# A change to a kernel

A Trainium2 kernel in Tile. Each change is traced through the code before it is run; then its result is given, and at the end why.

## The inputs

From the reference program:

~~~python
D_MODEL = 1024
BATCH = 1
SEQ = 2048
DEPTH = 1
N_ATTN_HEADS = 8
HEAD_DIM = 64
ATTN_WIDTH = N_ATTN_HEADS * HEAD_DIM
DILATED_PATTERNS = ((128, 1), (512, 4), (2048, 16))
SPAN = 128
MAX_DILATION = 16
PAD_MULT = MAX_DILATION * SPAN
LRU_WIDTH = D_MODEL // 2
N_LRU_BLOCKS = 8
LRU_BLOCK = LRU_WIDTH // N_LRU_BLOCKS
CONV_WIDTH = 4
LRU_C = 8.0
MIX_WIDTH = ATTN_WIDTH + LRU_WIDTH
IN_WIDTH = 3 * ATTN_WIDTH + 2 * LRU_WIDTH
D_FF = 4 * D_MODEL
NORM_EPS = 1e-6
kernel_name = "hybrid_dilated_attn_rglru_block"
_drawn_inputs = setup_inputs
def setup_inputs(seed: int = 0) -> dict:
    key = jax.random.key(seed)
    ks = jax.random.split(key, 20)
    f32 = jnp.float32
    def gain(k):
        return 1.0 + 0.05 * jax.random.normal(k, (DEPTH, D_MODEL), f32)
    u = jax.random.uniform(ks[10], (DEPTH, LRU_WIDTH), f32, 0.9, 0.999)
    a0 = u ** (1.0 / LRU_C)
    lru_lambda = jnp.log(a0) - jnp.log1p(-a0)
    return {
        "x": jax.random.normal(ks[0], (BATCH, SEQ, D_MODEL), f32),
        "mix_norm_pre": gain(ks[1]),
        "mix_norm_post": gain(ks[2]),
        "mlp_norm_pre": gain(ks[3]),
        "mlp_norm_post": gain(ks[4]),
        "w_in": jax.random.normal(ks[5], (DEPTH, D_MODEL, IN_WIDTH), f32) * D_MODEL ** -0.5,
        "conv_w": jax.random.normal(ks[6], (DEPTH, CONV_WIDTH, LRU_WIDTH), f32) * CONV_WIDTH ** -0.5,
        "conv_b": 0.01 * jax.random.normal(ks[7], (DEPTH, LRU_WIDTH), f32),
        "w_rgate": jax.random.normal(ks[8], (DEPTH, N_LRU_BLOCKS, LRU_BLOCK, LRU_BLOCK), f32) * LRU_BLOCK ** -0.5,
        "b_rgate": 0.01 * jax.random.normal(ks[9], (DEPTH, LRU_WIDTH), f32),
        "w_igate": jax.random.normal(ks[11], (DEPTH, N_LRU_BLOCKS, LRU_BLOCK, LRU_BLOCK), f32) * LRU_BLOCK ** -0.5,
        "b_igate": 0.01 * jax.random.normal(ks[12], (DEPTH, LRU_WIDTH), f32),
        "lru_lambda": lru_lambda,
        "w_out": jax.random.normal(ks[13], (DEPTH, MIX_WIDTH, D_MODEL), f32) * MIX_WIDTH ** -0.5,
        "w_ff_in": jax.random.normal(ks[14], (DEPTH, D_MODEL, D_FF), f32) * D_MODEL ** -0.5,
        "w_ff_out": jax.random.normal(ks[15], (DEPTH, D_FF, D_MODEL), f32) * D_FF ** -0.5,
    }
def setup_inputs(seed=0):
    import zlib
    import numpy as np
    out = dict(_drawn_inputs(seed))
    spreads = {}
    factors = {'b_rgate': 30.511, 'b_igate': 23.993}
    for name, (base, spread) in spreads.items():
        noise = np.random.default_rng([zlib.crc32(name.encode()), seed]).standard_normal(out[name].shape)
        drawn = base * np.exp(spread * noise) if base else spread * noise
        out[name] = __import__('jax').numpy.asarray(drawn.astype(out[name].dtype))
    for name, factor in factors.items():
        out[name] = (out[name] * factor).astype(out[name].dtype)
    return out
~~~

## The kernel

This version passes the check below. Parts that the changes do not touch are left out, as marked.

~~~python
import collections
import contextlib
import numpy as np
import concourse.bass as bass
import concourse.tile as tile
from concourse import mybir
F32 = mybir.dt.float32
F32R = mybir.dt.float32r
AF = mybir.ActivationFunctionType
ALU = mybir.AluOpType
PSUM = bass.MemoryType.PSUM
DRAM = bass.MemoryType.DRAM
P = 128
S = 2048
D = 1024
KT = D // P
TB = 512
NTB = S // TB
HD = 64
NP = 4
NQ = S // P
DFF = 4096
HT = 1024
FT = DFF // P
FC = 2
NC = 4
MR = P // NC
NBH = HT // TB
NQH = HT // P
SQ2PI = 0.7978845608028654
EPS = 1e-6
NEG = -1.0e30
def f32(ap):
    return ap.bitcast(F32)
def by_residue(ap):
    return ap.rearrange("p (c m) -> p c m", c=NC)
def in_time(ap):
    return ap.rearrange("p (m c) -> p c m", c=NC)
def split(nc, hi, lo, src, lo_eng=None):
    return (nc.scalar.copy(out=hi, in_=src),
            (lo_eng or nc.vector).tensor_tensor(out=lo, in0=src, in1=f32(hi), op=ALU.subtract))
def rsqrt_mean(nc, pool, ss, k, name, eps, e=None):
    v = e or nc.vector
    ms = pool.tile([P, k], F32, tag="rs_ms", bufs=2, name=f"ms_{name}")
    sd = pool.tile([P, k], F32, tag="rs_sd", bufs=2, name=f"sd_{name}")
    r0 = pool.tile([P, k], F32, tag="rs_r0", bufs=2, name=f"r0_{name}")
    t = pool.tile([P, k], F32, tag="rs_t", bufs=2, name=f"t_{name}")
    r = pool.tile([P, k], F32, tag="rs_r", bufs=4, name=f"r_{name}")
# ... lines 49 to 62 left out
def sumsq(nc, p, acc, src, name):
    junk = p.tile([P, src.shape[-1]], mybir.dt.bfloat16, tag="junk", bufs=1, name=f"junk_{name}")
    nc.scalar.activation(out=junk, in_=src, func=AF.Square, accum_out=acc)
class Project:
    def __init__(self, tc, p, pa, pl, bank, cst, scr, x, xT, g1, w_in):
        self.tc, self.nc, self.p, self.pa, self.bank, self.cst, self.scr = tc, tc.nc, p, pa, bank, cst, scr
        self.x, self.xT, self.w_in, self.pl, self.norm, self.ahead = x, xT, w_in, pl, {}, {}
        self.h, self.bc, self.lo = [None] * NBH, [None] * NBH, tc.nc.gpsimd
        self.g1 = p.tile([P, KT], F32, tag="g1", name="g1_sb")
        self.g1_d = g1
    def load_ahead(self, hf, ct):
        self.ahead[hf, ct] = self.load_w(hf, ct)
    def load_w(self, hf, ct, lo_eng=None, px=None):
        if (hf, ct) in self.ahead:
            return self.ahead.pop((hf, ct))
        nc, p = self.nc, px or self.p
        hi = p.tile([P, KT, P], F32R, tag="wH", bufs=4 if px else 2, name=f"wH{hf}_{ct}")
        lo = p.tile([P, KT, P], F32R, tag="wL", bufs=4 if px else 2, name=f"wL{hf}_{ct}")
        for half in range(2):
            k0 = half * (KT // 2)
            raw = (px or self.pa).tile([P, KT // 2, P], F32, tag="wraw", bufs=6 if px else 2, name=f"wraw{hf}_{ct}_{half}")
            nc.sync.dma_start(out=raw, in_=self.w_in[ct, :, k0:k0 + KT // 2, :])
            split(nc, hi[:, k0:k0 + KT // 2, :], lo[:, k0:k0 + KT // 2, :], raw, lo_eng=lo_eng or self.lo)
        return hi, lo
    def load_start(self, ct, px):
        nc, p = self.nc, px
        hi = p.tile([P, KT, P], F32R, tag="wH", bufs=4, name=f"wH0_{ct}")
        lo = p.tile([P, KT, P], F32R, tag="wL", bufs=4, name=f"wL0_{ct}")
        raws = [p.tile([P, KT // 2, P], F32, tag="wraw", bufs=6, name=f"wraw0_{ct}_{i}") for i in range(2)]
        jobs = list(START)
        def weights(k):
            while jobs and jobs[0][0] <= k:
                _, k0, k1 = jobs.pop(0)
                raw = raws[k0 // (KT // 2)][:, k0 % (KT // 2):k0 % (KT // 2) + k1 - k0, :]
                nc.sync.dma_start(out=raw, in_=self.w_in[ct, :, k0:k1, :])
                split(nc, hi[:, k0:k1, :], lo[:, k0:k1, :], raw)
        self.load_x(0, px, weights)
        return hi, lo
    def load_norm(self, tb, px=None):
# ... lines 102 to 105 left out
        ss = p.tile([P, 2, n], F32, tag="ss", bufs=2, name=f"ss{tb}")
        for j in range(n):
            for i in range(parts):
                if px:
                    t = px.tile([P, D], F32, tag="xn", bufs=4, name=f"xn{tb}_{j}")
                else:
                    t = self.pa.tile([P, TB], F32, tag="t512", bufs=3, name=f"xn{tb}_{j}_{i}")
# ... lines 113 to 117 left out
    def load_x(self, tb, px=None, also=None):
        nc, p = self.nc, self.p
        cs = slice(tb * TB, (tb + 1) * TB)
        row = []
        b = tb % NBH
        for k in range(KT):
            if k < KT - SH:
                raw = p.tile([P, TB], F32, tag=f"hL{b}_{k + SH}", bufs=1, name=f"xr{tb}_{k}")
            elif px and not b:
                raw = p.tile([P, TB], F32, tag=f"hL1_{k + SH - KT}", bufs=1, name=f"xr{tb}_{k}")
            elif px:
                raw = px.tile([P, TB], F32, tag="xl", bufs=2, name=f"xr{tb}_{k}")
            else:
                raw = self.pa.tile([P, TB], F32, tag="wraw", bufs=2, name=f"xr{tb}_{k}")
            nc.sync.dma_start(out=raw, in_=self.xT[k, :, cs])
            if tb == 0 and k == 0:
                nc.sync.dma_start(out=self.g1, in_=self.g1_d)
            hi = p.tile([P, TB], F32R, tag="hH", bufs=2 * KT, name=f"hH{tb}_{k}")
            lo = p.tile([P, TB], F32R, tag=f"hL{b}_{k}", bufs=1, name=f"hL{tb}_{k}")
            nc.scalar.activation(out=hi, in_=raw, func=AF.Identity, scale=self.g1[:, k:k + 1])
            nc.vector.scalar_tensor_tensor(out=lo, in0=raw, scalar=self.g1[:, k:k + 1], in1=f32(hi),
                                           op0=ALU.mult, op1=ALU.subtract)
            row.append((hi, lo))
            if also:
                also(k)
        self.h[tb % NBH] = row
    def spread_norm(self, tb):
        nc, p, r = self.nc, self.p, self.norm[tb]
        pbc = self.bank("X", f"pbc{tb}")
        for j in range(TB // P):
            dg = self.pa.tile([P, P], F32, tag="dg", bufs=2, name=f"dg{tb}_{j}")
            nc.vector.tensor_scalar(out=dg, in0=self.cst["ident"], scalar1=r[:, j:j + 1], scalar2=None, op0=ALU.mult)
            nc.tensor.matmul(pbc[:, j * P:(j + 1) * P], self.cst["ones"], dg, start=True, stop=True)
        bcast = p.tile([P, TB], F32, tag="bc", bufs=2, name=f"bc{tb}")
        nc.scalar.copy(out=bcast, in_=pbc)
        self.bc[tb % NBH] = bcast
    def product(self, hf, ct, w, b, tag="P"):
        hi, lo = w
        pe = self.nc.tensor
        z = self.bank(tag, f"z{hf}_{ct}_{b}")
        for k in range(KT):
            hh, hl = self.h[b][k]
            pe.matmul(z, hi[:, k, :], hh, start=(k == 0), stop=False)
            pe.matmul(z, hi[:, k, :], hl, start=False, stop=False)
            pe.matmul(z, lo[:, k, :], hh, start=False, stop=(k == KT - 1))
        return z
    def qkv(self, hf, pr):
        nc, p, scr = self.nc, self.p, self.scr
# ... lines 166 to 173 left out
        for kind, b in steps:
# ... lines 175 to 180 left out
                zn = self.pa.tile([P, TB], F32, tag="t512", bufs=3, name=f"zn{hf}_{ct}_{b}")
# ... lines 182 to 186 left out
                if kind < 2:
                    zh = self.pa.tile([P, TB], F32R, tag="zh", bufs=1, name=f"zh{hf}_{ct}_{b}")
                    zl = self.pa.tile([P, TB], F32R, tag="zl", bufs=1, name=f"zl{hf}_{ct}_{b}")
# ... lines 190 to 194 left out
                else:
# ... lines 196 to 199 left out
                    vs = self.pa.tile([P, TB // P, 2, 2, HD], F32R, tag="vst", bufs=1, name=f"vs{hf}_{ct}_{b}")
# ... lines 201 to 203 left out
    def recurrent_consts(self, conv_w, conv_b, w_r, b_r, w_i, b_i, lam):
        nc, p = self.nc, self.pl
        v, s, g = nc.vector, nc.scalar, nc.gpsimd
        self.cw = p.tile([P, 4, 4], F32, tag="cw", name="cw")
        nc.gpsimd.dma_start(out=self.cw, in_=conv_w)
        vec = self.vec = {}
        for nm, a in (("cb", conv_b), ("br", b_r), ("bi", b_i), ("lam", lam)):
            vec[nm] = p.tile([P, 4], F32, tag=f"vec_{nm}", name=f"vec_{nm}")
            nc.gpsimd.dma_start(out=vec[nm], in_=a)
        self.bd = {}
        for nm, a in (("r", w_r), ("i", w_i)):
            t = self.bd[nm] = p.tile([P, 4, P], F32, tag=f"bd_{nm}", name=f"bd_{nm}")
# ... lines 216 to 218 left out
        nl, ab, e, q, q2, hs = [p.tile([P, 4], F32, tag=f"sp{i}", name=f"sp{i}") for i in range(6)]
# ... lines 220 to 232 left out
        self.ncs = p.tile([P, 4], F32, tag="ncs", name="ncs")
        self.pcs = p.tile([P, 4], F32, tag="pcs", name="pcs")
# ... lines 235 to 238 left out
        self.tail = p.tile([P, 4, 3], F32, tag="tail", name="tail")
        v.memset(self.tail, 0.0)
        self.state = p.tile([P, 4], F32, tag="state", name="state")
        v.memset(self.state, 0.0)
    def recurrent(self, hf, cs, w=None, px=None):
        w = w or {k + c: self.load_w(hf, k + c, px=px) for c in cs for k in (12, 16)}
        for b in range(NBH):
            for c in cs:
                self.recurrent_block(hf, c, b, w[12 + c], w[16 + c], px)
    def recurrent_block(self, hf, c, b, wx, wg, px):
# ... lines 249 to 253 left out
        xr = p.tile([P, TB + 3], F32, tag="xr", bufs=1, name=f"xr{n}")
# ... lines 255 to 257 left out
        xc = p.tile([P, TB], F32, tag="xc", bufs=2 if p is self.pl else 1, name=f"xc{n}")
# ... lines 259 to 267 left out
        r = p.tile([P, TB], F32, tag="lr", bufs=1, name=f"r{n}")
        s.activation(out=r, in_=pr, func=AF.Tanh, scale=0.5, bias=vec["br"][:, c:c + 1])
        i = p.tile([P, TB], F32, tag="li", bufs=1, name=f"i{n}")
        s.activation(out=i, in_=pi, func=AF.Tanh, scale=0.5, bias=vec["bi"][:, c:c + 1])
        th = p.tile([P, TB], F32, tag="lt", bufs=1, name=f"th{n}")
        s.activation(out=th, in_=r, func=AF.Tanh, scale=self.pcs[:, c:c + 1], bias=self.pcs[:, c:c + 1])
        s.activation(out=r, in_=r, func=AF.Exp, scale=self.ncs[:, c:c + 1], bias=self.ncs[:, c:c + 1])
        a2 = p.tile([P, TB], F32, tag="la", bufs=1, name=f"a2{n}")
# ... lines 276 to 283 left out
        gr = p.tile([P, TB], F32, tag="gr", bufs=1, name=f"gr{n}")
        v.tensor_tensor(out=gr, in0=zg, in1=self.bc[b], op=ALU.mult)
        ge = p.tile([P, TB], F32, tag="ge", bufs=1, name=f"ge{n}")
# ... lines 287 to 294 left out
def scr_cols(t, b):
    return t[:, b * TB:(b + 1) * TB]
def twice(t):
    row, *rest = [list(x) for x in t.ap]
    return bass.AP(t.tensor, t.offset, [row, [0, 2], *rest])
def first_loads(nc, sh, scr):
    qs = sh.px.tile([P, HT], F32R, tag="w", bufs=WB, name="qs1_0")
    nc.sync.dma_start(out=f32(qs), in_=f32(scr["q"][1][0][0].rearrange("a c t -> c a t")))
    kh = sh.px.tile([P, 2 * HT], F32R, tag="r", bufs=RB, name="kh1_0")
    for x in range(2):
        nc.sync.dma_start(out=f32(kh[:, x * HT:(x + 1) * HT]), in_=f32(twice(scr["k"][x][0][0, 0])))
    return qs, kh
def attention(tc, p, bank, cst, scr, hf, mask_a_d, mask_b_d, pj, pw=None, px=None, first=None):
# ... lines 308 to 310 left out
    NK = (hf + 1) * HT
    NX = 2 * (hf + 1)
    mask_a = p.tile([P, 2 * P], F32, tag="mask_a", name=f"mask_a{hf}")
    nc.sync.dma_start(out=mask_a, in_=mask_a_d)
    mask_b = p.tile([P, NX * P], F32, tag="mask_b", name=f"mask_b{hf}")
    nc.sync.dma_start(out=mask_b, in_=mask_b_d[:, (4 - NX) * P:])
    def runs(t):
        return t.rearrange("p (i c n m) -> p i n c m", c=NC, n=4, m=MR)
    def transpose_split(blocks, dst_h, dst_l, name):
        t = bank("pT", f"pT{hf}_{name}")
        for i, blk in enumerate(blocks):
            pe.transpose(t[:, i * P:(i + 1) * P], blk, ident)
        split(nc, dst_h, dst_l, t[:, 0:len(blocks) * P])
    def across(t, i):
        a = t[:, (i - 1) * TB + 3 * MR:(i + 1) * TB]
        return bass.AP(a.tensor, a.offset, [list(a.ap[0]), [3 * P + MR, 2], [P, NC], [1, MR]])
    def probs(part, n):
        tags, bufs, n = (("thA", "tlA"), 1, n) if part == "A" else (("thB", "tlB"), 2, n)
        return [p.tile([P, (8 if hf else n) * P], F32R, tag=t, bufs=bufs, name=f"{t}{hf}") for t in tags]
    def fold(dst, o, pat, **kw):
        t = p.tile([HD, TB], F32, tag="fold", bufs=1, name="fold")
        s.copy(out=t, in_=o[HD:P, :])
        v.tensor_tensor(out=dst, in0=o[0:HD, :].rearrange(pat, **kw), in1=t.rearrange(pat, **kw), op=ALU.add)
# ... lines 334 to 338 left out
        def exps(parts=list(parts), cols=list(cols)):
            for j, (c0, w) in enumerate(parts):
                s.activation(out=sm[:, c0:c0 + w], in_=sm[:, c0:c0 + w], func=AF.Exp, scale=-1.0,
                             bias=st[:, 0, u, cols[j]:cols[j] + 1],
                             accum_out=st[:, 1, u, cols[j]:cols[j] + 1])
# ... lines 344 to 346 left out
    def head_loads(pr, u):
# ... lines 348 to 352 left out
        else:
            qs = pw.tile([P, HT], F32R, tag="w", bufs=WB, name=f"qs{n_}") if hf else p.tile([P, HT], F32R, tag="qs", bufs=2, name=f"qs{n_}")
        if given:
            kl = px.tile([P, NK], F32R, tag="r", bufs=RB, name=f"kl{n_}")
        elif px:
            kh, kl = [px.tile([P, NK], F32R, tag="r", bufs=4, name=f"k{x}{n_}") for x in "hl"]
        else:
            kh, kl = [p.tile([P, NK], F32R, tag=f"k{x}", bufs=2, name=f"k{x}{n_}") for x in "hl"]
        vb = p.tile([P, NX * NC, P], F32R, tag="vb", bufs=1 + hf, name=f"vb{n_}")
        qa = (pw or p).tile([P, HT], F32R, tag="w" if hf else "qa", bufs=WB if hf else 1, name=f"qa{n_}")
# ... lines 363 to 365 left out
        def by_runs():
            for i in range(NBH):
                v.tensor_copy(out=qa[:, i * TB:(i + 1) * TB].rearrange("p (n c m) -> p n c m", c=NC, m=MR), in_=runs(qs)[:, i])
# ... lines 369 to 385 left out
    def pair_loads(pr):
        n_ = f"{hf}_{pr}"
        st = {k: pj.tile([P, 2, 2, NQH], F32, tag=f"st{k}", bufs=2, name=f"st{k}{n_}") for k in "AB"}
        na = pj.tile([P, HT], F32, tag="na", bufs=1 + hf, name=f"na{n_}")
        nb = pj.tile([P, HT], F32, tag="nb", bufs=1 + hf, name=f"nb{n_}")
        return st, na, nb
    def values_a(pr):
        n_ = f"{hf}_{pr}"
        va = p.tile([P, NQH + hf, 2 * P], F32R, tag="va", bufs=1, name=f"va{n_}")
# ... lines 395 to 404 left out
    def units(pr):
        env = {}
        def pair_env():
            if not env:
                env["st"], env["na"], env["nb"] = pair_loads(pr)
                if not hf:
                    env["va"] = values_a(pr)
        def head(u):
            def get(rest=True):
                pair_env()
                if u not in env:
                    env["l", u] = head_loads(pr, u)
                    env[u] = next(env["l", u])
                for _ in env["l", u]:
                    if not rest:
                        break
                else:
                    if "va" not in env:
                        env["va"] = values_a(pr)
                return env[u]
            return get
        def part_a(u, b):
# ... lines 427 to 430 left out
            def scores(b2):
# ... lines 432 to 435 left out
                sm = p.tile([P, TB], F32, tag="sm", bufs=SMB[hf], name=f"sm{n_}_{n0}")
# ... lines 437 to 455 left out
            def turn(b2):
                if "p" not in loc:
                    loc["p"] = probs("A", 8)
                th, tl = loc["p"]
                sm, s0 = loc[b2]
                ts = slice(4 * b2 * P + s0, 4 * (b2 + 1) * P)
                transpose_split([sm[:, i:i + P] for i in range(s0, TB, P)], th[:, ts], tl[:, ts], f"{n_}_{b}_{b2}")
# ... lines 463 to 476 left out
        held = {}
        def part_b(u, c):
# ... lines 479 to 487 left out
            def scores(i):
# ... lines 489 to 491 left out
                if i == 0 or hf:
                    loc["s"] = (bank("S", f"SB{n_}_{c}_{i}"),
                                p.tile([P, TB], F32, tag="sm", bufs=SMB[hf], name=f"smB{n_}_{c}_{i}"))
# ... lines 495 to 506 left out
            def turn(k):
                if "p" not in loc:
                    loc["p"] = probs("B", 7 if hf else 3)
                th, tl = loc["p"]
                ts = slice(first[k], first[k] + len(groups[k]) * P)
                transpose_split([sms[i][0][:, sms[i][1] + x * P:sms[i][1] + (x + 1) * P] for x, i in groups[k]],
                                th[:, ts], tl[:, ts], f"B{n_}_{c}_{k}")
            def values():
# ... lines 515 to 528 left out
                if c % 2:
                    dst = env["nb"].rearrange("p (i c m) -> p c i m", c=NC, m=P)[row, c - 1:c + 1]
                    fold(dst, o, "p (c i m) -> p c i m", c=2, m=P)
            return [lambda i=i: scores(i) for i in range(2)], [lambda k=k: turn(k) for k in range(len(groups))], values
        todo = []
        for u in range(2):
            todo += [part_a(u, b) for b in range(NBH)] + [part_b(u, c) for c in range(NC)]
        def ending():
            return join(pr, env["st"], env["na"], env["nb"])
        return todo, ending, [head(u) for u in range(2)]
    def join(pr, st, na, nb):
        R = 2 * NQH
        dma = (g if hf else nc.sync).dma_start
        sas = [pj.tile([P, 4, 4, NC], F32, tag="sa", bufs=2, name=f"sa{hf}_{pr}_{k}") for k in range(2)]
# ... lines 543 to 548 left out
        for k, sa in enumerate(sas):
            for n in range(4):
                pe.matmul(pst[0:R, k * P + n * MR:k * P + (n + 1) * MR], sa[:, n].rearrange("p a c -> p (a c)"), cst["sel"][:, NC:],
                          start=True, stop=True)
            pe.transpose(pst[0:R, (2 + k) * P:(3 + k) * P], st["B"][:, k].rearrange("p u n -> p (u n)"), ident)
        yield
        mA, dA, mB, dB = [pst[0:R, i * P:(i + 1) * P] for i in range(4)]
        jt = pj.tile([P, TB], F32, tag="jt", bufs=1, name=f"jt{hf}_{pr}")
# ... lines 557 to 573 left out
        def weights(b):
            cc = (pw or p).tile([P, 2, TB], F32, tag="w" if hf else "co", bufs=WB if hf else 1, name=f"co{hf}_{pr}_{b}")
            for i in range(2):
                for u in range(2):
                    dma(out=cc[u * HD:(u + 1) * HD, i],
                        in_=scr["co"][hf][pr][i, u:u + 1, b * TB:(b + 1) * TB].partition_broadcast(HD))
            ccs.append(cc)
        amid = hf and pr < NP - 1
        e = v if hf else g
        for b in range(NBH):
            cs = slice(b * TB, (b + 1) * TB)
            if len(ccs) == b:
                yield
                weights(b)
                if hf and not amid:
                    weights(1)
                    yield True
                for _ in range(5 if amid else 0):
                    yield
# ... lines 593 to 601 left out
    def pair(pr):
        todo, ending, _ = units(pr)
        for scores, turn, values in todo:
            if len(turn) == 2:
                for f, t in zip(scores, turn):
                    f()
# ... lines 608 to 612 left out
        for _ in ending():
            pass
    return units if hf else pair
SMB = (3, 4)
WB = 5
RB = 4
GB = 6
SB = 4
BANKS = {"P": 2, "X": 1, "B": 2, "T": 2, "O": 1}
RINGS = {"A": "PPX", "C": "TTO"}
class Shared:
    def __init__(self, pg, bank):
        self.pg, self.bank = pg, bank
    def r(self, name, shape=(P, 4, TB)):
        return self.px.tile(list(shape), F32, tag="r", bufs=RB, name=name)
    def w(self, name, shape=(P, D)):
        return self.px.tile(list(shape), F32, tag="w", bufs=WB, name=name)
    def pair(self, name, shape):
        return [self.pg.tile(list(shape), F32R, tag=f"f{x}", bufs=GB, name=f"{name}{x}") for x in "HL"]
    def s(self, name, shape, dt=F32):
        return self.pg.tile(list(shape), dt, tag="s", bufs=SB, name=name)
def split_there(nc, hi, lo, lo_eng=None):
    split(nc, hi, lo, f32(lo), lo_eng)
def load_w_out(tc, p, w_out, hf, order, cst, between):
    nc = tc.nc
    wo = {}
    for k in reversed(order):
        wo[k] = [p.tile([P, D], F32R, tag=f"wo{x}{k}", name=f"wo{x}{hf}_{k}") for x in "HL"]
# ... lines 641 to 650 left out
class Norm:
    def __init__(self, nc, p, name, bufs=4):
        self.nc, self.st = nc, p.tile([P, 7], F32, tag="nm", bufs=bufs, name=f"nm_{name}")
        self.first, self.second = self.st[:, 0:1], self.st[:, 1:2]
    def half(self):
        e, st = self.nc.vector, self.st
        e.tensor_scalar(out=st[:, 2:3], in0=self.first, scalar1=1.0 / D, scalar2=EPS, op0=ALU.mult, op1=ALU.add)
        e.tensor_scalar(out=st[:, 3:4], in0=st[:, 2:3], scalar1=-0.5, scalar2=None, op0=ALU.mult)
    def full(self):
        v, st = self.nc.vector, self.st
        ss, c, h, r = self.second, st[:, 4:5], st[:, 5:6], st[:, 6:7]
        self.root = self.nc.scalar.activation(out=c, in_=ss, func=AF.Sqrt, scale=1.0 / D, bias=st[:, 2:3])
        v.tensor_scalar(out=h, in0=ss, scalar1=-0.5 / D, scalar2=st[:, 3:4], op0=ALU.mult, op1=ALU.add)
        v.reciprocal(out=c, in_=c)
        v.scalar_tensor_tensor(out=h, in0=c, scalar=h, in1=c, op0=ALU.mult, op1=ALU.mult)
        v.scalar_tensor_tensor(out=r, in0=h, scalar=1.5, in1=c, op0=ALU.add, op1=ALU.mult)
        return r
def mix_columns(nc, sh, scr, hf, order, t):
    mx = {}
    for g0 in range(0, KT, 4):
        n = f"{hf}_{t}_{g0}"
        hi, lo = sh.pair(f"m{n}", (P, 4, P))
        k0 = order[g0]
        sh.mixed = nc.sync.dma_start(out=f32(lo), in_=scr["mix"][hf][k0:k0 + 4, :, t * P:(t + 1) * P].rearrange("k p t -> p k t"))
        split_there(nc, hi, lo, nc.vector if hf and t == 0 else nc.gpsimd)
        for i, k in enumerate(order[g0:g0 + 4]):
            mx[k] = (hi[:, i, :], lo[:, i, :])
    return mx
class OutProj:
    def __init__(self, tc, sh, p, scr, hf, wo, order, x, g2, g3, late=None):
        self.nc, self.sh, self.p, self.scr, self.hf, self.wo, self.order, self.x = tc.nc, sh, p, scr, hf, wo, order, x
        self.tc, self.late = tc, late
        self.ahead = self.load(0)
        self.gb = []
        for n, src in (("2", g2), ("3", g3)):
            self.gb.append([sh.s(f"g{n}b{hf}_{i}", (P, TB)) for i in range(2)])
            for i, t in enumerate(self.gb[-1]):
                with tc.issue_after(late.ins) if late else contextlib.nullcontext():
                    self.nc.sync.dma_start(out=t, in_=src[:, i * TB:(i + 1) * TB].partition_broadcast(P))
    def product(self, t, i, mx):
        pe, order = self.nc.tensor, self.order
        o = self.sh.bank("AC"[i], f"m{self.hf}_{t}_{i}")
        ds = slice(i * TB, (i + 1) * TB)
        for k in order:
            (mh, ml), (wh, wl) = mx[k], self.wo[k]
            pe.matmul(o, mh, wh[:, ds], start=(k == order[0]), stop=False)
            pe.matmul(o, mh, wl[:, ds], start=False, stop=False)
            pe.matmul(o, ml, wh[:, ds], start=False, stop=(k == order[-1]))
        return o
    def load(self, t):
        tt = self.hf * NQH + t
        xt = self.sh.w(f"xt{tt}")
        with self.tc.issue_after(self.late.ins) if self.late else contextlib.nullcontext():
            self.nc.sync.dma_start(out=xt, in_=self.x[tt * P:(tt + 1) * P, :])
        return xt
    def finish(self, t, m):
        nc, sh = self.nc, self.sh
# ... lines 708 to 733 left out
LEFT = {1: "A11", 2: "A12", 3: "S4", 4: "A22", 5: "S1", 6: "S2", 7: "S3"}
RIGHT = {1: "B11", 2: "B21", 3: "B22", 4: "T4", 5: "T1", 6: "T2", 7: "T3"}
def sums_left(e, a11, a12, a21, a22, s1, s2, s3, s4):
    e(s1, a21, a22, ALU.add)
    e(s2, s1, a11, ALU.subtract)
    e(s3, a11, a21, ALU.subtract)
    e(s4, a12, s2, ALU.subtract)
def sums_right(e, b11, b12, b21, b22):
    e(b11, b12, b11, ALU.subtract)
    e(b12, b22, b12, ALU.subtract)
    e(b22, b22, b11, ALU.subtract)
    e(b21, b21, b22, ALU.subtract)
class Factors:
    EARLY, LATE = ("B11", "B21", "T3"), ("T2", "T4", "T1", "B22")
    def __init__(self, nc, sh, hf, pH):
        self.nc, self.sh, self.hf, self.H = nc, sh, hf, {}
        R = {k: sh.r(f"h2r{hf}_{k}", (P, KH, TB)) for k in ("12", "21", "11", "22")}
        self.R = [[R["11"], R["12"]], [R["21"], R["22"]]]
        self.tiles(pH, self.EARLY)
    def tiles(self, pH, names):
        for b in names:
            self.H[b] = [pH.tile([P, KH, TB], F32R, tag=f"h{x}{b}", name=f"h{x}{b}_{self.hf}") for x in "HL"]
    def split(self, b, src, cs, e=None):
        return split(self.nc, self.H[b][0][:, :, cs], self.H[b][1][:, :, cs], src[:, :, cs], lo_eng=e)
    def columns(self, ident, t, h2):
        nc, R = self.nc, self.R
# ... lines 760 to 773 left out
        if th == 0:
            self.split("B11", b11, cs)
            self.split("B21", b21, cs)
        else:
            self.done = self.split("T3", t3, cs)
            if c < 2:
                self.sums(g, cs)
    def sums(self, e, cs):
        (b11, t3), (b21, _) = self.R
        e.tensor_tensor(out=b11[:, :, cs], in0=t3[:, :, cs], in1=b11[:, :, cs], op=ALU.add)
        e.tensor_tensor(out=b21[:, :, cs], in0=b21[:, :, cs], in1=b11[:, :, cs], op=ALU.subtract)
    def late(self, b):
        (t2, _), (t4, b22) = self.R
        v = self.nc.vector
        for c in range(TB // P):
            cs = slice(c * P, (c + 1) * P)
            if b == "T2" and c > 1:
                self.sums(v, cs)
            if b == "T1":
                v.tensor_tensor(out=t2[:, :, cs], in0=b22[:, :, cs], in1=t2[:, :, cs], op=ALU.subtract)
            made = self.split(b, {"T2": t2, "T4": t4, "T1": t2, "B22": b22}[b], cs)
        return made
SCR = {m: i for i, m in enumerate((1, 2, 4, 5, 6, 7, 3))}
SCR_B = {5: 0, 7: 1, 4: 2, 6: 3}
AHEAD = {0: (1, 2, 7, 6, 5, 3, 4), 1: (1, 2, 7, 6, 5, 3, 4), 2: (1, 2)}
def early_factors(nc, sh, scr, w1, j):
    v, g = nc.vector, nc.gpsimd
    raw = [sh.s(f"er{j}_{i}", (P, KH, P)) for i in range(4)]
    a11, a12, a21, a22 = raw
    for i, t in enumerate(raw):
        nc.sync.dma_start(out=t, in_=w1[2 * j + i // 2][:, (i % 2) * KH:(i % 2 + 1) * KH])
    yield
    f = {}
    def made(m, src=None):
        if src is None:
            split_there(nc, *f[m])
        else:
            f[m] = sh.pair(f"e{j}_{m}", (P, KH, P))
            split(nc, *f[m], src)
        for d, t in zip(scr["f"][j, m], f[m]):
            g.dma_start(out=d, in_=f32(t).rearrange("p k t -> p (k t)"))
    def sub(m, x, y, op=ALU.subtract):
        f[m] = sh.pair(f"e{j}_{m}", (P, KH, P))
        v.tensor_tensor(out=f32(f[m][1]), in0=x, in1=y, op=op)
    sub(5, a21, a22, ALU.add)
    sub(7, a11, a21)
    sub(6, f32(f[5][1]), a11)
    v.tensor_tensor(out=a21, in0=a12, in1=f32(f[6][1]), op=ALU.subtract)
    made(7)
    yield
    made(6)
    made(5)
    yield
    for m, t in ((1, a11), (2, a12), (4, a22), (3, a21)):
        made(m, t)
        yield
def mlp_in(tc, sh, scr, hf, H, w1, w2, place):
    nc = tc.nc
    v, s, g, pe = nc.vector, nc.scalar, nc.gpsimd, nc.tensor
    def pair(j):
# ... lines 834 to 836 left out
        def load(f):
            if j < 2:
                return None, None
            t = sh.w(f"w1r{n}_{f}", (P, KT, P))
            nc.sync.dma_start(out=t, in_=w1[2 * j + f])
            return t[:, 0:KH], t[:, KH:KT]
        def factor(m, src):
            f[m] = sh.pair(f"f{n}_{m}", (P, KH, P))
            kept = [(scr["f"][j, m][i], f32(t).rearrange("p k t -> p (k t)")) for i, t in enumerate(f[m])] if m in AHEAD.get(j, ()) else []
            if kept and (hf or j < 2):
                for d, t in kept:
                    nc.sync.dma_start(out=t, in_=d)
                return
            split(nc, *f[m], src)
            for d, t in kept:
                g.dma_start(out=d, in_=t)
        def product(o, m, start):
            hi, lo = f[m]
            bh, bl = H[RIGHT[m]]
            for k in range(KH):
                pe.matmul(o, hi[:, k], bh[:, k], start=start and k == 0, stop=False, skip_group_check=True)
                pe.matmul(o, hi[:, k], bl[:, k], start=False, stop=False, skip_group_check=True)
                pe.matmul(o, lo[:, k], bh[:, k], start=False, stop=k == KH - 1, skip_group_check=True)
        def act(z, src):
            s.activation(out=z, in_=src, func=AF.Relu)
            s.activation(out=z, in_=z, func=AF.Square)
        def add(t, o):
            v.tensor_tensor(out=t, in0=o, in1=t, op=ALU.add)
# ... lines 865 to 867 left out
        a = sh.bank("A", f"za{n}")
        product(a, 1, True)
        yield
        factor(2, a12)
        b = sh.bank("C", f"zb{n}")
        product(b, 2, True)
        a21, a22 = load(1)
        yield
# ... lines 876 to 885 left out
        c = sh.bank("B", f"zc{n}")
        product(c, 7, True)
        yield
        if hf == 0 and j > 1:
# ... lines 890 to 914 left out
        A = place[0] if hf == 0 and j == NJ - 1 else sh.r(f"as{n}")
# ... lines 916 to 918 left out
        sh.stored = g.dma_start(out=scr["a"][hf][j][:, 3:7], in_=A)
# ... lines 920 to 922 left out
    def w2_sums(e, W):
        j = todo.pop(0)
        nc.sync.dma_start(out=W.rearrange("p (f a) d -> p f (a d)", f=2), in_=w2[2 * j:2 * j + 2].rearrange("f p d -> p f d"))
        with tc.issue_after(sh.made.ins):
            sums_right(lambda o, x, y, op: e.tensor_tensor(out=o, in0=x, in1=y, op=op), *[W[:, i] for i in range(4)])
        g.dma_start(out=scr["b"][j], in_=W)
    todo = list(range(NJ))
    return [pair(j) for j in range(NJ)]
def mlp_in_rest(pairs):
    for j in range(0, NJ, 2):
        both = pairs[j:j + 2]
        for i in TURNS[min(j // 2, 2)]:
            next(both[i])
        if j == NJ - 2:
            yield
        for x in both:
            next(x)
TURNS = [(0, 0, 1, 1), (1, 1, 0, 0, 1, 1, 0, 1, 0, 0, 1, 1), (0, 0, 1, 1, 0, 0, 1, 1, 0, 1, 0, 0, 1, 1)]
def mlp_out(tc, sh, p, cst, scr, hf, w2, g4, out, pl):
# ... lines 942 to 949 left out
    def factors(m, j):
        parts = load(m, j)
        for hi, lo in parts:
            split_there(nc, hi, lo)
        return [*parts[0], *parts[1]]
    def load(m, j):
        n = f"{hf}_{m}_{j}"
        i = m_at[m] * NJ + j
        at = (j + 4) % NJ if hf else (i + 3) % 4
        parts = []
        for x, src in (("a", scr["a"][hf][j][:, SCR[m]]),
                       ("b", scr["w2"][j][:, plain[m]] if m in plain else scr["b"][j][:, SCR_B[m]])):
            if not hf and i >= len(order) * NJ - 4:
                if x == "a":
                    t = sh.px.tile([P, 4, TB], F32R, tag="r", bufs=RB, name=f"r{n}")
                hi, lo = [t[:, 2 * (x == "b") + k] for k in range(2)]
            elif not hf and i < 4:
                t = pl.tile([P, D], F32R, tag=f"y{2 * i + (x == 'b')}", name=f"{x}{n}")
# ... lines 968 to 972 left out
            else:
                q = pl if at < EARLY7 else p
                hi, lo = [q.tile([P, TB], F32R, tag="e", bufs=4 * (EARLY7 - 4 if at < EARLY7 else NJ - EARLY7),
# ... lines 976 to 980 left out
    def product(o, t, j, fs, fresh):
        ah, al, bh, bl = fs
        ts = slice(t * P, (t + 1) * P)
        pe.matmul(o, ah[:, ts], bh, start=fresh and j == 0, stop=False, skip_group_check=True)
        pe.matmul(o, ah[:, ts], bl, start=False, stop=False, skip_group_check=True)
        pe.matmul(o, al[:, ts], bh, start=False, stop=j == NJ - 1, skip_group_check=True)
    def take(m, t, o):
        lo, hi = y[t], y[n4 + t]
        dst = {1: lo[:, left], 2: lo[:, left], 6: hi[:, left], 4: hi[:, left], 7: hi[:, right], 5: hi[:, right],
               3: lo[:, right]}[m]
        if m in (2, 4, 5 if hf else 7):
            v.tensor_tensor(out=dst, in0=o, in1=dst, op=ALU.add)
        else:
            s.copy(out=dst, in_=o)
    def gains():
        g4b.append(p.tile([P, D], F32, tag="g4b", name=f"g4b{hf}"))
        with tc.issue_after(cst["load"].ins):
            nc.sync.dma_start(out=g4b[0], in_=g4.partition_broadcast(P))
    def load_x2(tt):
        x2 = sh.w(f"x2e{tt}")
        with tc.issue_after(cst["load"].ins):
            nc.sync.dma_start(out=x2, in_=scr["x2"][tt])
        return x2
    def finish(t):
        tt = hf * NQH + t
        ss, c, h, r = [p.tile([P, 1], F32, tag=f"ss{k}", bufs=2, name=f"ss{k}{tt}") for k in range(4)]
# ... lines 1007 to 1027 left out
    def finish_left(t):
        tt = hf * NQH + t
        st = Norm(nc, p, f"y{tt}")
        x2 = load_x2(tt)
        sumsq(nc, p, st.first, y[t][:, left], f"y{tt}_0")
        st.half()
        g.tensor_tensor(out=y[t][:, left], in0=y[t][:, left], in1=g4b[0][:, left], op=ALU.mult)
        return st, x2
    def finish_right(t, o, st, x2):
        tt = hf * NQH + t
        sumsq(nc, p, st.second, o, f"y{tt}_1")
        v.tensor_tensor(out=y[t][:, right], in0=o, in1=g4b[0][:, right], op=ALU.mult)
        r = st.full()
        for ds in (left, right):
            v.scalar_tensor_tensor(out=y[t][:, ds], in0=y[t][:, ds], scalar=r, in1=x2[:, ds], op0=ALU.mult, op1=ALU.add)
            nc.sync.dma_start(out=out[tt // NC, tt % NC][:, ds], in_=y[t][:, ds])
    g4b, banks = [], {}
    if hf == 0:
        sets = [(m, j) for m in order for j in range(NJ)]
        made, jobs = {}, []
        def part(q):
            if q >= 4 * len(sets):
                return
            hi, lo = made[q // 4][q // 2 % 2]
            k = q % 2
            if k == 0:
                s.copy(out=hi, in_=f32(lo))
            else:
                v.tensor_tensor(out=lo, in0=f32(lo), in1=f32(hi), op=ALU.subtract)
# ... lines 1057 to 1061 left out
        for i, (m, j) in enumerate(sets):
            if j == 0:
                if m in (1, 2, 7):
                    o = [sh.bank(x, f"o{hf}_{m}_{t}") for t, x in enumerate("AOAA")]
                if m == 2:
                    gains()
            for k in {len(sets) - 20: (-2, -1), len(sets) - 14: (-4, -3)}.get(i, ()):
                made[len(sets) + k] = load(*sets[k])
            if 5 <= i < len(sets) - 7:
                made[i + 3] = load(*sets[i + 3])
            (ah, al), (bh, bl) = made[i]
            for t in range(n4):
                product(o[t], t, j, (ah, al, bh, bl), m in (1, 2, 7))
                part(4 * i + t + 4 + LEAD)
                if j == NJ - 1:
                    if not y:
                        y += [pl.tile([P, D], F32, tag=f"y{t}", name=f"y{hf}_{t}") for t in range(NQH)]
                    take(m, t, o[t])
                    if m in (2, 4):
                        jobs.append(finish(t if m == 2 else n4 + t))
                if jobs and t % 2 and next(jobs[0], True):
                    jobs.pop(0)
                yield
        for job in jobs:
            for _ in job:
                pass
        return
    ahead = [factors(order[0], j) for j in range(EARLY7 - 4)]
    yield
    for m, then in zip(order, (*order[1:], None)):
# ... lines 1092 to 1101 left out
        fs = []
        for j in range(NJ):
            f = ahead.pop(0) if ahead else factors(m, j)
            if last and j >= NJ // 2:
                fs.append(f)
                continue
# ... lines 1108 to 1110 left out
        if then:
            ahead = [factors(then, j) for j in range(NJ if then == order[-1] else 3)]
        if not y:
            for i in range(4):
                y2 = sh.r(f"y{hf}_{i}").rearrange("p a d -> p (a d)")
                y += [y2[:, :D], y2[:, D:]]
        for t in range(n4):
            if last:
                for j in range(NJ // 2, NJ):
                    product(o[t], t, j, fs[j - NJ // 2], fresh)
                    yield
                finish_right(t, o[t], *ends[t])
                continue
            take(m, t, o[t])
            if m == 4:
                for _ in finish(n4 + t):
                    pass
def interleave(units, rest):
    ends = []
    def fill(n, then=None):
        for i in range(n):
            next(rest, None)
            if i == 0 and then:
                then()
        if ends and next(ends[0], True):
            ends.pop(0)
    todo, loads = [], []
    for pr in range(NP):
# ... lines 1139 to 1141 left out
        loads += load
    n = len(todo) // len(loads)
    for _ in range(8):
        fill(FIRSTFILL // 8)
        loads[0](False)
    loads.pop(0)
    for f in todo[0][0]:
        fill(2, f())
    for k, (_, turn, values, ending) in enumerate(todo):
        ahead = todo[k + 1][0] if k + 1 < len(todo) else [lambda: None] * 2
        early = k % n < 4 and loads
        if early:
            loads[0](False)
        turn[0]()
        fill(2)
        fill(2, ahead[0]())
        if early:
            loads[0](False)
            if k % n == 3:
                loads.pop(0)
        turn[1]()
        fill(2)
        fill(1 if k + n >= len(todo) else 2 - k % 2, ahead[1]())
        values()
        if ending:
# ... lines 1167 to 1171 left out
FIRSTFILL = 32
LEAD = 4
EARLY7 = 10
NJ = FT // 2
KH = KT // 2
ORDER2 = (1, 6, 5, 3, 2, 7, 4), (1, 2, 6, 7, 5, 4, 3)
START = ((0, 0, 2), (1, 2, 4), (3, 4, 8))
def trunk(tc, x, xT, g1, g2, g3, g4, w_in, conv_w, conv_b, w_r, b_r, w_i, b_i, lam, w_out, w1, w2,
# ... lines 1180 to 1182 left out
    def sb(name, side):
        return tc.tile_pool(name=name, bufs=1, side=side, reuse_waits="tile")
    def pp(name, side):
        return tc.tile_pool(name=name, bufs=1, side=side, space=PSUM, reuse_waits="tile")
    order = [4, 5, 6, 7, 0, 1, 2, 3]
    with (
        tc.tile_pool(name="cst", bufs=1, side="left") as c,
        tc.tile_pool(name="scr", bufs=1, space=DRAM) as d,
    ):
        cst = {}
        cst["ident"] = c.tile([P, P], F32, name="ident")
        nc.gpsimd.dma_start(out=cst["ident"], in_=ident_d)
        cst["sel"] = c.tile([P, NC + MR], F32, name="sel")
        nc.gpsimd.dma_start(out=cst["sel"], in_=sel_d)
        cst["ones"] = c.tile([P, P], F32, name="ones")
        nc.vector.memset(cst["ones"], 1.0)
        cst["eps"] = c.tile([P, 1], F32, name="eps")
        eps = c.tile([P, 1], F32, name="eps0")
        nc.vector.memset(eps, EPS)
        nc.scalar.activation(out=cst["eps"], in_=eps, func=AF.Identity)
        rs2 = c.tile([P, S // P], F32, name="rs2")
        def halves(shape, dt, n, nm):
            return [[d.tile(shape, dt, name=f"s{nm}{hf}_{i}") for i in range(n)] for hf in range(2)]
        scr = {
# ... lines 1207 to 1210 left out
            "mix": [d.tile([KT, P, HT], F32, name=f"smix{hf}") for hf in range(2)],
            "x2": [d.tile([P, D], F32, name=f"sx2{i}") for i in range(S // P)],
            "a": [[d.tile([P, 7, TB], F32, name=f"sa{hf}_{j}") for j in range(NJ)] for hf in range(2)],
            "b": [d.tile([P, 4, TB], F32, name=f"sb{j}") for j in range(NJ)],
            "w2": [d.tile([P, 3, TB], F32, name=f"sw2{j}") for j in range(NJ)],
            "f": {(j, m): d.tile([2, P, TB], F32, name=f"sf{j}_{m}") for j in AHEAD for m in AHEAD[j]},
            "wout": [d.tile([P, D], F32, name=f"swo{k}") for k in range(KT)],
# ... lines 1218 to 1221 left out
        def bank(tag, name):
            if tag in RINGS:
                turn[tag] += 1
                tag = RINGS[tag][turn[tag] % 3 - 1]
            return banks.tile([P, TB], F32, tag=tag, bufs=BANKS[tag], name=name)
        wst = contextlib.ExitStack()
        def load_wo(hf, between=lambda: None):
            return load_w_out(tc, wst.enter_context(sb(f"wo{hf}", "right")), scr["wout"], hf, order, cst, between)
        with contextlib.ExitStack() as st:
# ... lines 1231 to 1236 left out
            with sb("x0", "right") as px:
# ... lines 1238 to 1248 left out
                pj.load_norm(3, px)
            products = [(t[0], *map(int, t[1:])) for t in f"{ORDER} {BETWEEN} {LATER}".split() if t[0] in "qr"]
            copies = [(scr["wout"][k], w_out[k]) for k in order]
            for j in range(NJ):
                copies += [(scr["w2"][j][:, 0], w2[2 * j][:, 0:TB]),
                           (scr["w2"][j][:, 1:3], w2[2 * j + 1].rearrange("p (a d) -> p a d", a=2))]
            def run(steps):
                for kind, *arg in [(t[0], *map(int, t[1:])) for t in steps.split()]:
                    if kind == "q":
                        pj.qkv(*arg)
                    elif kind == "r":
                        pj.recurrent(arg[0], (arg[1],))
                    elif kind == "a":
                        attend(*arg)
                    else:
                        pj.load_x(*arg)
                        pj.spread_norm(*arg)
                    n = 8 if kind == "r" and arg[0] else 1 if len(copies) > 2 * NJ else 0
                    with tc.issue_after(cst["pool"].ins):
                        for dst, src in copies[:n]:
                            nc.gpsimd.dma_start(out=dst, in_=src)
                    del copies[:n]
                    if kind in "qr":
                        products.pop(0)
                        if products:
                            nxt, hf, i = products[0]
                            pj.load_ahead(hf, i if nxt == "q" else 12 + i)
            place = {"S": ("B", "B"), "pT": ("T", "T"), "o": ("O", "T")}
            with sb("at0", "right") as pa:
                attend = attention(tc, pa, lambda k, n: bank(place[k][0], n), cst, scr, 0, mask_a, mask_b, pa)
                run(ORDER)
            pg = per.enter_context(sb("g2", "right"))
            sh = Shared(pg, bank)
            run(BETWEEN)
            lst.close()
            wo = load_wo(0)
            pj.lo = nc.vector
            early = [early_factors(nc, sh, scr, w1, j) for j in range(2)]
            for step in LATER.split():
                run(step)
                for _ in range(5):
                    if early and next(early[0], True):
                        early.pop(0)
            for rest in early:
                for _ in rest:
                    pass
            ready = [mix_columns(nc, sh, scr, 0, order, t) for t in range(2)]
        sh.px = per.enter_context(sb("px", "left"))
        def half(hf, wo, mx):
            with contextlib.ExitStack() as st:
                F = Factors(nc, sh, hf, st.enter_context(sb(f"hA{hf}", "left")))
                h2 = {}
                po = st.enter_context(sb(f"op{hf}", "left"))
                with contextlib.nullcontext():
                    place = [po.tile([P, 4, TB], F32, name=f"place{hf}")]
                    op = OutProj(tc, sh, po, scr, hf, wo, order, x, g2, g3, sh.mixed if hf else None)
                    def columns(t):
                        F.columns(cst["ident"], t, h2.pop(t))
                    for t in range(NQH):
                        m = [op.product(t, 0, mx[t])]
                        if t > 1:
                            columns(t - 2)
                        m.append(op.product(t, 1, mx[t]))
                        h2[t] = op.finish(t, m)
                        if t < NQH - 2:
                            with tc.issue_after(op.squared.ins):
                                mx.append(mix_columns(nc, sh, scr, hf, order, t + 2))
                    wst.close()
                    F.tiles(st.enter_context(sb(f"hB{hf}", "right")), F.LATE)
                    pairs = mlp_in(tc, sh, scr, hf, F.H, w1, w2, place)
                    next(pairs[0])
                    columns(NQH - 2)
                    for j in (0, 1, 1, 2):
                        next(pairs[j])
                    columns(NQH - 1)
                    for j in (2, 0):
                        next(pairs[j])
                    made = F.done
                    for step in (1, "T2", 0, "T4", 1, "T1", 0, 1, "B22"):
                        with tc.issue_after(made[0].ins), tc.issue_after(made[1].ins):
                            if step in F.LATE:
                                made = F.late(step)
                            else:
                                next(pairs[step])
                sh.made = made[1]
                end = mlp_in_rest(pairs)
                next(end)
            return end
        def run_all(steps):
            for _ in steps:
                pass
        with per, tc.manual_schedule(engines={mybir.EngineType.PE}):
            end = half(0, wo, ready)
            with sb("y0", "left") as pl, sb("z0", "left") as p:
                rest = mlp_out(tc, sh, p, cst, scr, 0, w2, g4, out, pl)
                next(rest)
                first = first_loads(nc, sh, scr)
                run_all(end)
                cst["stored"] = sh.stored
                with sb("at1", "right") as pa:
                    with tc.manual_schedule(engines={mybir.EngineType.Activation, mybir.EngineType.DVE, mybir.EngineType.SP}):
                        last = interleave(attention(tc, pa, lambda k, n: bank(place[k][1], n), cst, scr, 1, mask_a, mask_b, p,
                                             sh.px, sh.px, first), rest)
                calls = []
                def between():
                    for _ in range(4):
                        next(rest, None)
                    calls.append(0)
                    if len(calls) == 4:
                        run_all(last)
                wo = load_wo(1, between)
                run_all(rest)
                with tc.issue_after(cst["load"].ins):
                    ready = [mix_columns(nc, sh, scr, 1, order, t) for t in range(2)]
            end = half(1, wo, ready)
            with sb("y1", "left") as pl, sb("z1", "left") as p:
                rest = mlp_out(tc, sh, p, cst, scr, 1, w2, g4, out, pl)
                next(rest)
                run_all(end)
                run_all(rest)
FIRST = 0
SH = 2
ORDER = "q00 r02 q01 a0 r03 q02 a1 q03 x2 x3 a2 q10 a3"
BETWEEN = "r10 r11 r12 r13"
LATER = "q11 q12 q13"
def _by_residue(t):
    return t.reshape(NTB, P, NC, -1).transpose(0, 2, 1, 3).reshape(t.shape)
def _constants():
    run = np.arange(P).reshape(MR, NC).T.reshape(-1)
    dist = run[:, None] + P - np.concatenate([run, run + P])[None, :]
    mask_a = -np.where((dist >= 0) & (dist <= P), 0.0, NEG).astype(np.float32)
    dist = np.arange(P)[:, None] + 3 * P - np.arange(4 * P)[None, :]
    mult = ((dist >= 0) & (dist <= P)) * 1 + ((dist >= 0) & (dist % 4 == 0))
    mask_b = -np.where(mult > 0, np.log(np.maximum(mult, 1)), NEG).astype(np.float32)
    i = np.arange(P)[:, None]
    sel = np.concatenate([i // MR == np.arange(NC), i % MR == np.arange(MR)], axis=1).astype(np.float32)
    return np.eye(P, dtype=np.float32), sel, mask_a, mask_b
# ... lines 1386 to 1403 left out
def kernel(**inputs):
# ... lines 1405 to 1408 left out
    for i, a in enumerate(_layout(inputs)):
        a = np.ascontiguousarray(a)
        arrays[f"in_{i}_dram"] = a
        args.append(nc.dram_tensor(f"in_{i}_dram", a.shape, mybir.dt.from_np(a.dtype), kind="ExternalInput").ap())
    out = nc.dram_tensor("out_0_dram", (1, S, D), F32, kind="ExternalOutput").ap()
    with tile.TileContext(nc, schedule_with_timeline_sim=True) as tc:
        trunk(tc, *args, out)
    r = _run(nc, [arrays], core_ids=[0])
    return r.results[0]["out_0_dram"]
~~~

## The check

Each version is built for the chip and then run in the instruction-level simulator with its race detector on. The run must end, and the outputs must be finite and agree with the reference within bounds. A version can fail by a data race, a semaphore race, a deadlock, NaN or inf, wrong values, a read of memory that it has not written, or a refusal by the build. The simulator fills memory that was never written with NaN and refuses most reads of bytes that still belong to an earlier tile. Tile gives a tile its slot at its first write; tiles of one tag take their slots in the order in which the code first writes them, while other ready work may be reordered; a deadlock over slots is found when the kernel is built. The race detector takes semaphore waits and drains, with what follows from them, as order. Queue order serves between TensorE's matmuls and transposes, except in the row-tile case below; on another engine it does not order a compute instruction's write after an earlier compute instruction's read, whatever the distance. It also counts as data races, when nothing orders them, two engines on one PSUM bank and 32-partition quadrant, reads included; two matmuls from different row tiles of one tiling mode into one bank and quadrant; and two Pool instructions in which different Q7 cores both read or both write the same 16 partitions, the cores being counted from each operand's start partition. A wait on an engine's compute instruction covers its earlier compute instructions. Most reads of SBUF or PSUM bytes last written under another tensor's name are refused, padding included.

## Change 1, to the kernel above

~~~diff
--- before.py
+++ after.py
@@ -1263,7 +1263,7 @@
                     else:
                         pj.load_x(*arg)
                         pj.spread_norm(*arg)
-                    n = 8 if kind == "r" and arg[0] else 1 if len(copies) > 2 * NJ else 0
+                    n = 1 if len(copies) > 2 * NJ else 6 if kind in "qr" and arg[0] else 0
                     with tc.issue_after(cst["pool"].ins):
                         for dst, src in copies[:n]:
                             nc.gpsimd.dma_start(out=dst, in_=src)
@@ -1279,16 +1279,15 @@
                 run(ORDER)
             pg = per.enter_context(sb("g2", "right"))
             sh = Shared(pg, bank)
-            run(BETWEEN)
+            early = [early_factors(nc, sh, scr, w1, j) for j in range(2)]
+            for step in BETWEEN.split():
+                run(step)
+                for _ in range(4 if step in ("q11", "q12") else 0):
+                    next(early[step == "q12"], None)
             lst.close()
             wo = load_wo(0)
             pj.lo = nc.vector
-            early = [early_factors(nc, sh, scr, w1, j) for j in range(2)]
-            for step in LATER.split():
-                run(step)
-                for _ in range(5):
-                    if early and next(early[0], True):
-                        early.pop(0)
+            run(LATER)
             for rest in early:
                 for _ in rest:
                     pass
@@ -1369,8 +1368,8 @@
 FIRST = 0
 SH = 2
 ORDER = "q00 r02 q01 a0 r03 q02 a1 q03 x2 x3 a2 q10 a3"
-BETWEEN = "r10 r11 r12 r13"
-LATER = "q11 q12 q13"
+BETWEEN = "r10 q11 r11 q12 r12 r13"
+LATER = "q13"
 def _by_residue(t):
     return t.reshape(NTB, P, NC, -1).transpose(0, 2, 1, 3).reshape(t.shape)
 def _constants():
~~~

### Trace

1. Hunks in order.
 (a) `n = 1 if len(copies) > 2 * NJ else 6 if kind in "qr" and arg[0] else 0`: how many DRAM-to-DRAM copies follow each step on the Pool queue (`scr["wout"]`, `scr["w2"]`).
 (b) `early` is made before the BETWEEN loop. Four `next` calls on `early[0]` follow `q11`, and four on `early[1]` follow `q12`. The five-per-step loop over LATER goes. Touches tags `s` (SB = 4), `fH`/`fL` (GB = 6) and `scr["f"]`.
 (c) BETWEEN becomes `r10 q11 r11 q12 r12 r13` and LATER `q13`. Touches `wH`/`wL`, `self.ahead`, `pj.lo`, and the place of `lst.close()`.

2. Copies. Question: are all of them still issued? `copies` has 8 for wout plus 2 × 16 = 32 for w2, 40 in all. In ORDER the steps `q00 r02 q01 a0 r03 q02 a1 q03` each take 1, so 32 remain. `x2 x3 a2` give 0, because 32 > 32 is false and their kinds are not q or r. Step `q10` has `arg[0] = 1` and takes 6, leaving 26. `a3` gives 0. Then `r10` leaves 20, `q11` 14, `r11` 8, `q12` 2, and `r12` takes the last 2 (the slice is shorter than 6). `r13` and `q13` find the list empty. The wout part is issued before `load_wo(0)`, and the w2 part well before `mlp_out` loads it. `cst["pool"]` is set on a line left out, but the step `q00` already uses it, so it exists by `q10`. Nothing is lost.

3. Weights read ahead. `products` is built from `ORDER`, `BETWEEN` and `LATER` joined, so it follows the new order. After `r10` the next is `q11`, giving `load_ahead(1, 1)`. After `q11` the next is `r11`, giving `load_ahead(1, 13)`, which `recurrent` pops by `load_w(1, 13)` before it loads `(1, 17)`. After `r13`, `load_ahead(1, 3)` serves `q13`. At most one pair is ahead at a time, and a recurrent step holds two, which fits `bufs` 2 of `wH`. The keys match.

4. `pj.lo`. Steps `q11` and `q12` now split weights while `self.lo` is `gpsimd`. The operation is a `tensor_tensor` subtract of `raw` and `hi`, both SBUF tiles, into `lo` in SBUF. The Trainium skill's GPSIMD page bars that engine from PSUM, where none of these operands lies, and the weights read ahead in ORDER are already split on `gpsimd` in the kernel above, so the operands are legal.

5. `lst.close()`. The recurrent steps of BETWEEN that use `self.pl` (`tail`, `state`, `cw`) are `r10` to `r13`, all still before the close. Only `q13` follows, and q steps ran after the close before the change, so they do not rest on that pool. The per-channel state is kept in `tail` and `state`, which no printed line of `qkv` touches, so by those lines q steps placed between the r steps do not disturb it. `qkv` itself is partly left out; no guess is made about its hidden lines.

6. Trips of one `early_factors` generator.
 next 1: four `sh.s` tiles `er{j}_0..3` (a11, a12, a21, a22) and their DMAs, then `yield`.
 next 2: `sub(5, a21, a22, ALU.add)`, `sub(7, a11, a21)`, `sub(6, ...)`, the update of a21 in place, `made(7)`, `yield`.
 next 3: `made(6)`, `made(5)`, `yield`.
 next 4: `made(1, a11)`, `yield`.
 next 5, 6, 7: `made(2, a12)`, `made(4, a22)`, `made(3, a21)`.
 The eighth call ends it.

7. What the old loop did with these. After `q11` came five calls on `early[0]`; after `q12` two more brought it to its seventh yield, the next call ended and popped it, and the two calls left in that step went to `early[1]`. So the code wrote everything of j = 0, `made(3, a21)` included, before the first raw tile of j = 1.

8. What the new loop does. `step == "q12"` is False at `q11`, so index 0: `early[0]` gets calls 1 to 4 and stops after `made(1, a11)`. At `q12` the index is 1: `early[1]` gets calls 1 to 4. Only after `run(LATER)` does `for rest in early` finish `early[0]` with `made(2)`, `made(4)`, `made(3)`, and then `early[1]`. Question: can j = 1 get its four raw tiles while j = 0 still owes three reads?

9. Tag `s`. `sh.s` gives `tag="s", bufs=SB` with SB = 4, and `er0_0` to `er0_3` take all four slots. `er0_0` (a11) is last read by `made(1, a11)`, so its slot comes free and `er1_0` takes it. `er0_1` (a12) is read later by `made(2, a12)`, `er0_3` (a22) by `made(4, a22)`, and `er0_2` (a21) by `made(3, a21)`. None of these three slots is released before those reads. So `er1_1`, `er1_2` and `er1_3` each wait for one of them. One free slot against four wanted.

10. Could the scheduler close that by moving the reads of j = 0 ahead of the DMAs of j = 1? The reads are independent of j = 1's data, and other ready work may be reordered. But `made(2, a12)` first does `f[m] = sh.pair(...)`, a new tile of tags `fH` and `fL`, whose first write is the split's. Tiles of one tag are first written in code order. In code order the fL sequence is j = 0: 5, 7, 6, 1; then j = 1: 5, 7, 6, 1; and only then j = 0: 2, 4, 3. (Pair 5's lo is written in `sub(5, a21, a22, ALU.add)`.) So `made(2, a12)` of j = 0 must follow j = 1's pair 5.

11. The chain closes. j = 1's pair 5 lo is made from a21 and a22, that is `er1_2` and `er1_3`. By step 9 these come after `er1_1` in tag `s`, and they need slots of `er0_1`, `er0_2` or `er0_3`. Those slots wait for `made(2)`, `made(4)`, `made(3)` of j = 0. By step 10 these wait for j = 1's pair 5 in tag `fL`. That is a cycle over slots: raw tiles of j = 1 → splits of j = 0 → pair 5 of j = 1 → raw tiles of j = 1. It does not depend on timing.

12. Does the size of the f tag alter this? GB = 6 and j = 0 uses four by then, so pair 5 of j = 1 has a free slot. What it lacks is its input, so spare f slots do not break the cycle. No other printed line frees an `s` slot: the later users (`gb` in `OutProj`) come after.

13. Space. Hunk (b) puts tags `s` and `f` to use while `lst` is still open, but the pool `g2` was already entered before `lst.close()`, with the same tags, counts and shapes. The total on that side cannot be formed from the printed lines.

14. Weighing. Copies, read-ahead keys, engine legality and the closing of `lst` hold. The raw tiles of `early[1]` against the unfinished `early[0]` form a slot cycle that stands on every schedule and should be met when the kernel is built. The forecast is a deadlock.

Verdict before the run: it deadlocks (chance of passing: 4 in 100).

### Result

The version deadlocked.

~~~text
DeadlockException: Deadlock detected!
Tile er1_1_5482 (needed by I-5486, InstDMACopy from kernel.py::804) is waiting for a slot of tag 's' of pool 'g2' (bufs=4); all of that tag's slots are held by er0_1_4996, er0_2_4997, er0_3_4998, er1_0_5481.
If the tiles on a line above must be live at the same time, raise bufs= for their tag or give some of them another tag.
  line 1413, in kernel: with tile.TileContext(nc, schedule_with_timeline_sim=True) as tc:
~~~

## Trying a fix

Steps 9 to 11 found this: `er1_0` took the slot of `er0_0`, and `er1_1` waits at tag `s` (bufs=4) behind `er0_1`, `er0_2` and `er0_3`. The repair must write all seven trips of `early[0]` before `early[1]` starts, so 4 becomes 7.

~~~diff
--- before.py
+++ after.py
@@ -1283,5 +1283,5 @@
             for step in BETWEEN.split():
                 run(step)
-                for _ in range(4 if step in ("q11", "q12") else 0):
+                for _ in range(7 if step in ("q11", "q12") else 0):
                     next(early[step == "q12"], None)
             lst.close()
~~~

Seven calls after `q11` write `made(2, a12)`, `made(4, a22)` and `made(3, a21)` before any `er1` tile, so every wait in tags `s`, `fH` and `fL` points back in code order. No tile is added. What remains is a second fault hidden by the build's stop, such as the Pool's share of the weight splits in `q11` to `q13`. This looks unlikely, so passing is favoured. Chance of passing: 85 in 100.

The patched version passed the check.

The run confirms the cure on the simulator; the patched version was not run on a chip. The patch adds no excess order and gives up the four-call pacing; `for rest in early` then writes nothing. "Must" is too strong: raising `SB` to 7 would also give `er1_0` to `er1_3` their slots beside the three that `early[0]` still holds, but its space is unproven and it was not run. The forecast's fear of Pool splits was not borne out; no hunk was run alone.

## Why change 1 failed

The check's statement decides this: tiles of one tag are first written in code order, so a split that fills a later tile of that tag cannot be moved ahead of the earlier tiles' first writes to free the slot that it reads. That a slot comes free only after its tile's last access, here a read, completes the rule. Before the change, the loop over LATER drained `early[0]` to its end before its first call on `early[1]`. The part of the `f` tags comes from the code, not from the message.

On a chip. The build stops while the instructions are being ordered, so no program exists and nothing reaches a chip.

The trace in hindsight. The forecast was right, and steps 8 to 11 decided it. The message agrees with step 9 on which tiles hold the slots. Recounted: 40 copies, 32 left before `q10`, then 26, 20, 14, 8, 2, 0; seven yields, and an eighth call to end.

Step 5 rests partly on `qkv`, some lines of which are left out. The message bears out step 12: the tag that ran out is `s`. The patched version keeps the copy count and the step order, and its pass settles steps 2, 3, 4, 5 and 13 for the simulator.

To carry over. When a change suspends one generator and starts a second that draws from the same tag, list which slots the first still has to read and whether its remaining steps first write another tag shared with the second. If those steps are written later in the code than the second's first writes, the slots may never come free.
